# First FFN's start-up: loading and splitting of the four unfolded gate/up weight blocks, and the order of their matmuls

A Trainium2 kernel in Tile, reviewed for correctness before it was run.

## The reference

~~~python
import math
import jax, jax.numpy as jnp
from jax import lax
import numpy as np
D_MODEL = 1024
BATCH = 1
SEQ = 512
DEPTH = 2
HEAD_DIM = 64
A_HEADS = 4
DILATED_PATTERNS = ((128, 1), (512, 4), (2048, 16))
WIN_BLOCK = 64
B_HEADS = 8
MLA_Q_LORA = 384
MLA_KV_LORA = 256
MLA_NOPE = 64
MLA_ROPE = 32
MLA_V = 64
ROPE_THETA = 10000.0
C_HEADS = 4
DIFF_QK = 32
DIFF_V = 64
D_FF = 2816
QUERY_BLOCK = 128
EPS = 1e-6
NEG_INF = -1e30
A_COLS = 3 * A_HEADS * HEAD_DIM
B_COLS = MLA_Q_LORA + MLA_KV_LORA + MLA_ROPE
C_COLS = 2 * (C_HEADS * 2 * DIFF_QK) + C_HEADS * DIFF_V
N_IN = A_COLS + B_COLS + C_COLS
D_MIX = A_HEADS * HEAD_DIM + B_HEADS * MLA_V + C_HEADS * DIFF_V
kernel_name = "hybrid_dilated_mla_diff_macaron_encoder"
def rmsnorm(x, gain):
    xf = x.astype(jnp.float32)
    y = xf * lax.rsqrt(jnp.mean(xf * xf, axis=-1, keepdims=True) + EPS)
    return y.astype(x.dtype) * gain
def swiglu(h, w_gate, w_up, w_down):
    return (jax.nn.silu(h @ w_gate) * (h @ w_up)) @ w_down
def alibi_slopes():
    n = A_HEADS + C_HEADS
    s = jnp.asarray([2.0 ** (-8.0 * (i + 1) / n) for i in range(n)], dtype=jnp.float32)
    return s[0::2], s[1::2]
def rope(t, pos):
    half = t.shape[-1] // 2
    inv = ROPE_THETA ** (-jnp.arange(half, dtype=jnp.float32) / half)
    ang = pos.astype(jnp.float32)[..., None, None] * inv
    cos, sin = jnp.cos(ang), jnp.sin(ang)
    tf = t.astype(jnp.float32)
    t1, t2 = tf[..., :half], tf[..., half:]
    return jnp.concatenate([t1 * cos - t2 * sin, t2 * cos + t1 * sin], axis=-1).astype(t.dtype)
def dilated_branch(q, k, v, pos, slopes, dilation, radius):
    B, S, H, E = q.shape
    L = S // dilation
    def to_res(t):
        return t.reshape(B, L, dilation, H, E).transpose(0, 2, 3, 1, 4)
    qr, kr, vr = to_res(q), to_res(k), to_res(v)
    pr = pos.reshape(B, L, dilation).transpose(0, 2, 1)
    nb = -(-L // WIN_BLOCK)
    Lp = nb * WIN_BLOCK
    K = WIN_BLOCK + 2 * radius
    qr = jnp.pad(qr, ((0, 0), (0, 0), (0, 0), (0, Lp - L), (0, 0)))
    kpad = ((0, 0), (0, 0), (0, 0), (radius, radius + Lp - L), (0, 0))
    kr, vr = jnp.pad(kr, kpad), jnp.pad(vr, kpad)
    pq = jnp.pad(pr, ((0, 0), (0, 0), (0, Lp - L)))
    pk = jnp.pad(pr, ((0, 0), (0, 0), (radius, radius + Lp - L)))
    slab = jnp.arange(nb)[:, None] * WIN_BLOCK + jnp.arange(K)[None, :]
    ks = jnp.take(kr, slab, axis=3)
    vs = jnp.take(vr, slab, axis=3)
    pks = jnp.take(pk, slab, axis=2)
    qb = qr.reshape(B, dilation, H, nb, WIN_BLOCK, E)
    pqb = pq.reshape(B, dilation, nb, WIN_BLOCK)
    off = jnp.arange(K)[None, :] - radius - jnp.arange(WIN_BLOCK)[:, None]
    kabs = slab - radius
    valid = (jnp.abs(off) <= radius)[None] & ((kabs >= 0) & (kabs < L))[:, None, :]
    sc = jnp.einsum('bdhnqe,bdhnke->bdhnqk', qb, ks).astype(jnp.float32) * (E ** -0.5)
    dist = jnp.abs(pqb[..., :, None] - pks[..., None, :]).astype(jnp.float32)
    sc = sc - slopes[None, None, :, None, None, None] * dist[:, :, None]
    sc = jnp.where(valid, sc, NEG_INF)
    m = jnp.max(sc, axis=-1)
    p = jnp.exp(sc - m[..., None])
    s = jnp.sum(p, axis=-1)
    o = jnp.einsum('bdhnqk,bdhnke->bdhnqe', p, vs.astype(jnp.float32)) / s[..., None]
    o = o.reshape(B, dilation, H, Lp, E)[:, :, :, :L].transpose(0, 3, 1, 2, 4).reshape(B, S, H, E)
    m = m.reshape(B, dilation, H, Lp)[..., :L].transpose(0, 3, 1, 2).reshape(B, S, H)
    s = s.reshape(B, dilation, H, Lp)[..., :L].transpose(0, 3, 1, 2).reshape(B, S, H)
    return o, m, s
def dilated_attention(q, k, v, pos, slopes):
    outs = [dilated_branch(q, k, v, pos, slopes, d, w // 2 // d) for (w, d) in DILATED_PATTERNS]
    m_all = jnp.max(jnp.stack([m for (_, m, _) in outs]), axis=0)
    wts = [s * jnp.exp(m - m_all) for (_, m, s) in outs]
    num = sum(w[..., None] * o for w, (o, _, _) in zip(wts, outs))
    return num / sum(wts)[..., None]
def mla_attention(q, k, v):
    B, H, S, Dk = q.shape
    nq = S // QUERY_BLOCK
    scale = Dk ** -0.5
    qb = q.reshape(B, H, nq, QUERY_BLOCK, Dk).transpose(2, 0, 1, 3, 4)
    vf = v.astype(jnp.float32)
    def one(qi):
        sc = jnp.einsum('bhqe,bhke->bhqk', qi, k).astype(jnp.float32) * scale
        return jnp.einsum('bhqk,bhkv->bhqv', jax.nn.softmax(sc, axis=-1), vf)
    o = lax.map(one, qb)
    return o.transpose(1, 0, 3, 2, 4).reshape(B, S, H, v.shape[-1])
def diff_attention(q, k, v, pos, slopes, lam):
    B, H, _, S, E = q.shape
    nq = S // QUERY_BLOCK
    scale = E ** -0.5
    qb = q.reshape(B, H, 2, nq, QUERY_BLOCK, E).transpose(3, 0, 1, 2, 4, 5)
    pqb = pos.reshape(B, nq, QUERY_BLOCK).transpose(1, 0, 2)
    vf = v.astype(jnp.float32)
    def one(args):
        qi, pi = args
        sc = jnp.einsum('bhcqe,bhcke->bhcqk', qi, k).astype(jnp.float32) * scale
        dist = jnp.abs(pi[:, :, None] - pos[:, None, :]).astype(jnp.float32)
        sc = sc - slopes[None, :, None, None, None] * dist[:, None, None]
        a = jax.nn.softmax(sc, axis=-1)
        return jnp.einsum('bhqk,bhkv->bhqv', a[:, :, 0] - lam * a[:, :, 1], vf)
    o = lax.map(one, (qb, pqb))
    return o.transpose(1, 0, 3, 2, 4).reshape(B, S, H, v.shape[-1])
def token_mixing(h, pos, w_in, mla_q_norm, mla_w_uq, mla_kv_norm, mla_w_ukv,
                 lq1, lk1, lq2, lk2, diff_head_norm, w_out, layer_idx):
    B, S, _ = h.shape
    slopes_a, slopes_c = alibi_slopes()
    proj = h @ w_in
    a_part, b_part, c_part = jnp.split(proj, [A_COLS, A_COLS + B_COLS], axis=-1)
    qa, ka, va = [t.reshape(B, S, A_HEADS, HEAD_DIM) for t in jnp.split(a_part, 3, axis=-1)]
    out_a = dilated_attention(qa, ka, va, pos, slopes_a).astype(h.dtype)
    c_q, c_kv, k_pe = jnp.split(b_part, [MLA_Q_LORA, MLA_Q_LORA + MLA_KV_LORA], axis=-1)
    qfull = (rmsnorm(c_q, mla_q_norm) @ mla_w_uq).reshape(B, S, B_HEADS, MLA_NOPE + MLA_ROPE)
    q_b = jnp.concatenate([qfull[..., :MLA_NOPE], rope(qfull[..., MLA_NOPE:], pos)], axis=-1)
    kv = (rmsnorm(c_kv, mla_kv_norm) @ mla_w_ukv).reshape(B, S, B_HEADS, MLA_NOPE + MLA_V)
    k_rot = jnp.broadcast_to(rope(k_pe[:, :, None, :], pos), (B, S, B_HEADS, MLA_ROPE))
    k_b = jnp.concatenate([kv[..., :MLA_NOPE], k_rot], axis=-1)
    v_b = kv[..., MLA_NOPE:]
    out_b = mla_attention(q_b.transpose(0, 2, 1, 3), k_b.transpose(0, 2, 1, 3),
                          v_b.transpose(0, 2, 1, 3)).astype(h.dtype)
    nqk = C_HEADS * 2 * DIFF_QK
    q_c, k_c, v_c = jnp.split(c_part, [nqk, 2 * nqk], axis=-1)
    q_c = q_c.reshape(B, S, C_HEADS, 2, DIFF_QK).transpose(0, 2, 3, 1, 4)
    k_c = k_c.reshape(B, S, C_HEADS, 2, DIFF_QK).transpose(0, 2, 3, 1, 4)
    v_c = v_c.reshape(B, S, C_HEADS, DIFF_V).transpose(0, 2, 1, 3)
    lam_init = 0.8 - 0.6 * math.exp(-0.3 * layer_idx)
    lam = (jnp.exp(jnp.sum(lq1.astype(jnp.float32) * lk1.astype(jnp.float32)))
           - jnp.exp(jnp.sum(lq2.astype(jnp.float32) * lk2.astype(jnp.float32))) + lam_init)
    o_c = diff_attention(q_c, k_c, v_c, pos, slopes_c, lam).astype(h.dtype)
    out_c = rmsnorm(o_c, diff_head_norm) * (1.0 - lam_init)
    mixed = jnp.concatenate([out_a.reshape(B, S, -1), out_b.reshape(B, S, -1),
                             out_c.reshape(B, S, -1)], axis=-1)
    return mixed @ w_out
def setup_inputs(seed: int = 0) -> dict:
    key = jax.random.key(seed)
    ks = iter(jax.random.split(key, 32))
    f32 = jnp.float32
    def dense(shape, fan_in):
        return jax.random.normal(next(ks), shape, f32) * (fan_in ** -0.5)
    def gain(shape):
        return 1.0 + 0.02 * jax.random.normal(next(ks), shape, f32)
    return {
        "x": jax.random.normal(next(ks), (BATCH, SEQ, D_MODEL), f32),
        "positions": jnp.broadcast_to(jnp.arange(SEQ, dtype=jnp.int32), (BATCH, SEQ)),
        "ffn1_norm": gain((DEPTH, D_MODEL)),
        "ffn1_w_gate": dense((DEPTH, D_MODEL, D_FF), D_MODEL),
        "ffn1_w_up": dense((DEPTH, D_MODEL, D_FF), D_MODEL),
        "ffn1_w_down": dense((DEPTH, D_FF, D_MODEL), D_FF),
        "mix_norm": gain((DEPTH, D_MODEL)),
        "w_in": dense((DEPTH, D_MODEL, N_IN), D_MODEL),
        "mla_q_norm": gain((DEPTH, MLA_Q_LORA)),
        "mla_w_uq": dense((DEPTH, MLA_Q_LORA, B_HEADS * (MLA_NOPE + MLA_ROPE)), MLA_Q_LORA),
        "mla_kv_norm": gain((DEPTH, MLA_KV_LORA)),
        "mla_w_ukv": dense((DEPTH, MLA_KV_LORA, B_HEADS * (MLA_NOPE + MLA_V)), MLA_KV_LORA),
        "diff_lambda_q1": 0.1 * jax.random.normal(next(ks), (DEPTH, DIFF_QK), f32),
        "diff_lambda_k1": 0.1 * jax.random.normal(next(ks), (DEPTH, DIFF_QK), f32),
        "diff_lambda_q2": 0.1 * jax.random.normal(next(ks), (DEPTH, DIFF_QK), f32),
        "diff_lambda_k2": 0.1 * jax.random.normal(next(ks), (DEPTH, DIFF_QK), f32),
        "diff_head_norm": gain((DEPTH, DIFF_V)),
        "w_out": dense((DEPTH, D_MIX, D_MODEL), D_MIX),
        "ffn2_norm": gain((DEPTH, D_MODEL)),
        "ffn2_w_gate": dense((DEPTH, D_MODEL, D_FF), D_MODEL),
        "ffn2_w_up": dense((DEPTH, D_MODEL, D_FF), D_MODEL),
        "ffn2_w_down": dense((DEPTH, D_FF, D_MODEL), D_FF),
        "final_norm": gain((D_MODEL,)),
    }
def reference(x, positions, ffn1_norm, ffn1_w_gate, ffn1_w_up, ffn1_w_down, mix_norm, w_in,
              mla_q_norm, mla_w_uq, mla_kv_norm, mla_w_ukv, diff_lambda_q1, diff_lambda_k1,
              diff_lambda_q2, diff_lambda_k2, diff_head_norm, w_out, ffn2_norm, ffn2_w_gate,
              ffn2_w_up, ffn2_w_down, final_norm):
    for l in range(DEPTH):
        x = x + 0.5 * swiglu(rmsnorm(x, ffn1_norm[l]), ffn1_w_gate[l], ffn1_w_up[l], ffn1_w_down[l])
        x = x + token_mixing(rmsnorm(x, mix_norm[l]), positions, w_in[l], mla_q_norm[l], mla_w_uq[l],
                             mla_kv_norm[l], mla_w_ukv[l], diff_lambda_q1[l], diff_lambda_k1[l],
                             diff_lambda_q2[l], diff_lambda_k2[l], diff_head_norm[l], w_out[l], l)
        x = x + 0.5 * swiglu(rmsnorm(x, ffn2_norm[l]), ffn2_w_gate[l], ffn2_w_up[l], ffn2_w_down[l])
    return rmsnorm(x, final_norm)
_drawn_inputs = setup_inputs
def setup_inputs(seed=0):
    import zlib
    import numpy as np
    out = dict(_drawn_inputs(seed))
    spreads = {}
    factors = {'ffn1_norm': 4.17,
     'mix_norm': 2.944,
     'mla_q_norm': 8.0,
     'mla_kv_norm': 8.0,
     'diff_lambda_k2': 4.032,
     'diff_head_norm': 5.375,
     'ffn2_norm': 5.408,
     'final_norm': 2.741}
    for name, (base, spread) in spreads.items():
        noise = np.random.default_rng([zlib.crc32(name.encode()), seed]).standard_normal(out[name].shape)
        drawn = base * np.exp(spread * noise) if base else spread * noise
        out[name] = __import__('jax').numpy.asarray(drawn.astype(out[name].dtype))
    for name, factor in factors.items():
        out[name] = (out[name] * factor).astype(out[name].dtype)
    return out
~~~

## The kernel before

This version passed the check below.

Parts that the change does not touch are left out, as marked.

~~~python
import heapq
import math
from contextlib import ExitStack
from functools import partial
import numpy as np
import concourse.bass as bass
import concourse.tile as tile
from concourse import mybir
F32 = mybir.dt.float32
F32R = mybir.dt.float32r
I32 = mybir.dt.int32
AF = mybir.ActivationFunctionType
ALU = mybir.AluOpType
AX = mybir.AxisListType
P = 128
D = 1024
S = 512
DEPTH = 2
DFF = 2816
KD = D // P
QC = S // P
NJ = DFF // P
NH = (12, 10)
HD = KD // 2
HS = S // 2
EPS = 1e-6
CUT = 288
A_SLOPE = [2.0 ** -(2 * i + 1) for i in range(4)]
C_SLOPE = [2.0 ** -(2 * i + 2) for i in range(4)]
BIG = 3.0e38
G_F1, G_MIX, G_F2, G_FIN, G_Q, G_KV, G_DH = 0, 16, 32, 48, 56, 62, 66
NG = 68
C_ID, C_BONES, C_ONES, C_INV, C_SGN, C_CSC, C_ASC = 0, 128, 256, 384, 385, 386, 388
NCONST = 390
# ... lines 35 to 40 left out
class View:
    def __init__(self, base, box, shape, cuts, plain=True):
        self.base, self.box, self.shape, self.cuts, self.plain = base, box, shape, cuts, plain
    def __getitem__(self, idx):
# ... lines 45 to 64 left out
        return v
    def _same(self, cut, shape=None, plain=None):
        v = View(self.base, self.box, self.shape if shape is None else shape, self.cuts + [cut],
                 self.plain if plain is None else plain)
        if hasattr(self, "dims"):
            v.dims = self.dims
        return v
    def bitcast(self, dt):
        return self._same(lambda t: t.bitcast(dt))
    def rearrange(self, pattern, shape, **kw):
# ... lines 75 to 87 left out
class Rows:
    def __init__(self, n, tiles):
        self.n, self.tiles = n, tiles
    def __getitem__(self, idx):
# ... lines 92 to 105 left out
SETS = {AF.Silu: 1, AF.Exp: 2, AF.Ln: 2, AF.Sin: 3}
HOP = {("PE", "ACT"): 140, ("PE", "DVE"): 140, ("ACT", "DVE"): 70, ("DVE", "ACT"): 70, ("ACT", "PE"): 205, ("DVE", "PE"): 200,
       ("POOL", "PE"): 90, ("ACT", "POOL"): 155, ("DVE", "POOL"): 145, ("POOL", "ACT"): 15, ("POOL", "DVE"): 15}
class Recorder:
# ... lines 110 to 147 left out
    def add(self, eng, what, fn, args, kw, after):
# ... lines 149 to 175 left out
        for v in o.writes:
            inside = lambda box: all(y[0] <= x[0] and x[1] <= y[1] for x, y in zip(box, v.box))
            v.base.log = [e for e in v.base.log if not inside(e[1])] if v.plain else v.base.log
            v.base.log.append((o.idx, v.box, True))
        o.deps = deps
        self.ops.append(o)
        return o
    def spans(self):
        first, last = {}, {}
        for o in self.ops:
            for k, b in o.bases.items():
                first.setdefault(k, (o.idx, b))
                last[k] = o.idx
        load = {p: np.zeros(len(self.ops) + 1, np.int32) for p in self.sizes}
        for k, (i, b) in first.items():
            if b.pool in load:
                load[b.pool][i] += 1
                load[b.pool][last[k] + 1] -= 1
        return {p: np.cumsum(a) for p, a in load.items()}, {k: i for k, (i, b) in first.items()}, last
    def schedule(self):
        ops = self.ops
# ... lines 197 to 199 left out
        for o in ops:
            waits[o.idx] = len(o.deps)
            for i in o.deps:
                outs[i].append(o.idx)
        load, first, last = self.spans()
        engines = ["PE", "ACT", "DVE", "POOL", "DMA"]
        free_at = {e: 0.0 for e in engines}
# ... lines 207 to 222 left out
        while nleft:
            while releases and releases[0][0] <= t:
                _, k, pool, n = heapq.heappop(releases)
                room[pool] += 1
                spare[pool].append(n)
                load[pool][oldest:last[k] + 1] -= 1
            moved = True
            while moved:
                moved = False
                for e in engines:
# ... lines 233 to 236 left out
                    while q and len(put) < 96:
# ... lines 238 to 241 left out
                        if ok:
                            need = {}
                            for k, b in o.bases.items():
                                if k not in left and b.pool in room:
                                    need.setdefault(b.pool, []).append(first[k])
                            for p, fs in need.items():
                                f = max(fs)
# ... lines 249 to 251 left out
                        if ok:
                            pick = o
                            break
                        put.append(item)
                    for item in put:
                        heapq.heappush(q, item)
# ... lines 258 to 272 left out
                    nleft -= 1
                    order.append(o)
                    end = o.end + o.lat
                    for k, b in o.bases.items():
                        if k not in left:
                            left[k] = [b.users, 0.0]
                            if b.pool in room:
                                room[b.pool] -= 1
                                b.place = spare[b.pool].pop(0)
                                load[b.pool][oldest:first[k]] += 1
                        l = left[k]
                        l[0] -= 1
# ... lines 285 to 310 left out
    def issue(self):
        for o in self.schedule():
            for b in o.bases.values():
                if b.tile is None:
                    kw = {} if b.place is None else {"tag": f"{b.pool}{b.place}"}
                    b.tile = self.pools[b.pool].tile(b.shape, b.dtype, name=b.name, **kw)
# ... lines 317 to 328 left out
class Kern:
# ... lines 330 to 339 left out
    def slot(self, s, dt=F32, parts=P):
        return self.nc.tile("slots", [parts, S], dt, s)
    def pair(self, s):
        return self.slot(s + "h", F32R), self.slot(s + "l", F32R)
    def rows(self, s, shape, dt=F32R):
# ... lines 345 to 348 left out
        return Rows(n, [self.nc.tile("slots", [P, min(n, shape[1] - i)] + list(shape[2:]), dt, s)
                        for i in range(0, shape[1], n)])
    def bigt(self, s, shape, dt=F32):
        return self.nc.tile("big", shape, dt, s)
    def ps(self, s):
        return self.nc.tile("psum", [P, S], F32, s)
    def col(self, s, n=1):
        return self.nc.tile("small", [P, n], F32, s)
    def start(self, steps):
        self.running.append(steps)
    def tick(self):
        for g in list(self.running):
            if next(g, 1):
                self.running.remove(g)
    def ticking(self, steps):
        for _ in steps:
            self.tick()
    def settle(self):
        while self.running:
            self.tick()
    def stream(self, blocks):
        self.pieces = []
        self.loads = []
        for n, b in enumerate(blocks):
            at = len(self.pieces)
            if isinstance(b, tuple):
                bs = [[w[:, i // 2, HD * (i % 2):HD * (i % 2) + HD] for i in range(4)] for w in b]
                self.pieces += [(kind, b) for kind in "abcd" for b in bs]
                self.loads += [at + i for i in (0, 1, 4, 5, 2, 3, 6, 7)]
            else:
                self.pieces.append(("slow" if n in self.slow else "", b))
                self.loads.append(at)
        self.raw = {}
        self.halves = {}
        self.nload = self.nsplit = self.nget = 0
    def load_piece(self, n):
        nc = self.nc
        kind, b = self.pieces[n]
        if kind in ("", "slow"):
            t = self.rows("wr", b.shape, F32)
            for i, a in enumerate(t.tiles):
                nc.sync.dma_start(a, b[:, t.n * i:t.n * i + a.shape[1]])
            return t
        if kind == "d":
            return None
        t = self.rows("wr", (P, 2, HD, P), F32)
        if kind == "a":
            nc.sync.dma_start(t[:, 0], b[0])
            nc.sync.dma_start(t[:, 1], b[2])
            nc.gpsimd.dma_start(t[:, 1], b[0], accum_op=ALU.add)
        elif kind == "b":
            nc.sync.dma_start(t[:, 1], b[3])
        else:
            nc.sync.dma_start(t[:, 0], b[2])
            nc.gpsimd.dma_start(t[:, 0], b[3], accum_op=ALU.add)
            nc.sync.dma_start(t[:, 1], b[1])
        return t
    def split_piece(self, n):
        nc = self.nc
        kind = self.pieces[n][0]
        t = self.raw[n]
        if kind == "b":
            nc.vector.tensor_tensor(t[:, 0], self.raw[n + 2][:, 0], self.raw[n - 2][:, 0], ALU.add)
        elif kind == "d":
            t = self.rows("wr", (P, 1, HD, P), F32)
            nc.vector.tensor_tensor(t[:, 0], self.raw[n - 4][:, 0], self.raw[n - 2][:, 1], ALU.add)
        hi, lo = (Rows(t.n, [self.nc.tile("slots", a.shape, F32R, s) for a in t.tiles]) for s in ("wh", "wl"))
        for a, h, l in zip(t.tiles, hi.tiles, lo.tiles):
            nc.scalar.copy(h, a)
            (nc.gpsimd if kind == "slow" else nc.vector).tensor_tensor(l, a, h.bitcast(F32), ALU.subtract)
        self.halves[n] = (hi, lo)
    def advance(self, ahead=1):
        while self.nload < len(self.pieces):
            n = self.loads[self.nload]
            if self.nload >= self.nget + T["load" if self.pieces[n][0] in tuple("abcd") else "plainload"]:
                break
            if n not in self.raw:
                self.raw[n] = self.load_piece(n)
            self.nload += 1
        fold = self.pieces[self.nget][0] in tuple("abcd")
        while self.nsplit < len(self.pieces) and self.nsplit < self.nget + 1 + (T["split"] if fold else ahead):
            n = self.nsplit
            if n not in self.halves:
                kind = self.pieces[n][0]
                if any(m not in self.raw for m in ((n, n + 2) if kind == "b" else (n,))):
                    break
                self.split_piece(n)
            self.nsplit += 1
    def weight(self, ahead=1):
        self.advance(ahead)
        w = self.halves.pop(self.nget)
        self.raw.pop(self.nget - 6, None)
        self.nget += 1
        return w
    def mm3(self, ps, a, b, first, last, **kw):
        mm = partial(self.nc.tensor.matmul, **kw)
        mm(ps, a[0], b[0], start=first, stop=False)
        mm(ps, a[0], b[1], start=False, stop=False)
        mm(ps, a[1], b[0], start=False, stop=last)
# ... lines 448 to 471 left out
    def norm_split(self, nm, src, gain):
        nc = self.nc
        hi, lo = self.pair("xg")
        nc.scalar.activation(hi, src, AF.Copy, scale=gain)
        nm.xg.append((hi, lo))
        return lambda: nc.vector.scalar_tensor_tensor(lo, src, gain, hi.bitcast(F32), ALU.mult, ALU.subtract)
    def norm_fold(self, nm, src, gain, m):
        nc = self.nc
        left, right = slice(0, HS), slice(HS, S)
        g = self.slot("xg")
        nm.xg[m] = g
        nc.scalar.activation(g, src, AF.Copy, scale=gain)
        if m < HD:
            if nm.plain:
                b = [a[:, left] for a in nm.plain[m]]
            else:
                b = self.slot("b11", F32R)
# ... lines 489 to 491 left out
            yield
            if not nm.plain:
                nc.vector.tensor_tensor(b[1], g[:, left], b[0].bitcast(F32), ALU.subtract)
            nc.vector.tensor_tensor(t[:, left], g[:, left], g[:, right], ALU.subtract)
# ... lines 496 to 503 left out
            return
        m -= HD
        t, fac, g1 = nm.t[m], nm.fac[m], nm.xg[m]
        vh, vl = nm.plain[m + HD] if nm.plain else self.pair("v")
        if not nm.plain:
            nc.scalar.activation(vh, src, AF.Copy, scale=gain)
        t34 = self.slot("t34")
# ... lines 511 to 517 left out
        nc.scalar.copy(h, t34)
        if not nm.plain:
            nc.vector.tensor_tensor(vl, g, vh.bitcast(F32), ALU.subtract)
        yield
# ... lines 522 to 525 left out
    def new_norm(self, dim=D, table=False, fold=False):
        nm = Kern.Norm()
        nm.fold, nm.fac, nm.t, nm.plain, nm.n = fold, {}, {}, None, 0
        nm.xg, nm.acc, nm.r, nm.rc, nm.dim, nm.table = {} if fold else [], None, None, None, dim, table
        return nm
# ... lines 531 to 541 left out
        y = self.slot("y")
        nc.scalar.activation(y, ps, AF.Ln, scale=1.0 / dim)
        nc.scalar.activation(y, y, AF.Exp, scale=-0.5)
        yield
        t = self.slot("nt")
        nc.vector.scalar_tensor_tensor(t, y, -0.5, y, ALU.mult, ALU.mult)
        nc.vector.scalar_tensor_tensor(t, ps, 1.0 / dim, t, ALU.mult, ALU.mult)
        r = self.slot("r")
        nc.vector.scalar_tensor_tensor(r, t, 1.5, y, ALU.add, ALU.mult)
        return r
    def split_steps(self, src, s, scale=None, eng=None, into=None):
        hi, lo = into or (self.pair(s))
        nc = self.nc
        if scale is None:
            nc.scalar.copy(hi, src)
            yield
            (eng or nc.vector).tensor_tensor(lo, src, hi.bitcast(F32), ALU.subtract)
        else:
            nc.scalar.activation(hi, src, AF.Copy, scale=scale)
            yield
            nc.vector.scalar_tensor_tensor(lo, src, scale, hi.bitcast(F32), ALU.mult, ALU.subtract)
        return hi, lo
    def rcol_steps(self, nm):
        nc = self.nc
        while nm.r is None:
            yield
        yield
        yield
        ps = self.ps("rc")
        for t in range(QC):
            nc.tensor.transpose(ps[:, t:t + 1], nm.r[0:1, t * P:(t + 1) * P], self.ident[0:1, 0:1])
        yield
        c = self.col("rcol", 4)
        nc.vector.tensor_copy(c, ps[:, 0:QC])
        nm.rc = c
    def setup(self, blocks):
        nc, io = self.nc, self.io
        warm = self.slot("warm")
        nc.vector.memset(warm, 0.0)
        ps = self.ps("warm")
        for n in (S, S, P):
            nc.tensor.matmul(ps[:, 0:n], warm[:, 0:P], warm[:, 0:n], start=True, stop=True)
        self.gains = nc.tile("keep", [P, NG], F32, "gains")
        nm = self.new_norm(table=True, fold=True)
        self.stream(blocks)
        src = self.pieces[0][1]
        t, hi, lo = self.rows("wr", src.shape, F32), self.rows("wh", src.shape), self.rows("wl", src.shape)
        def part(i, c):
            a, h, l = (v.tiles[i][:, c] for v in (t, hi, lo))
            nc.sync.dma_start(a, src[:, HD * i + c.start:HD * i + c.stop])
            nc.scalar.copy(h, a)
            nc.vector.tensor_tensor(l, a, h.bitcast(F32), ALU.subtract)
        part(0, slice(0, 2))
        x = [self.slot("x") for _ in range(KD)]
        nm.plain = []
        for k in range(KD):
            nc.sync.dma_start(x[k], io["xT"][:, k, :])
            if k == 0:
                nc.sync.dma_start(self.gains, io["gains"])
            g = self.gains_cols(G_F1, k)
            xh, xl = self.pair("xg")
            nc.scalar.activation(xh, x[k], AF.Copy, scale=g)
            nc.vector.scalar_tensor_tensor(xl, x[k], g, xh.bitcast(F32), ALU.mult, ALU.subtract)
            nm.plain.append((xh, xl))
            if k == 0:
                part(0, slice(2, HD))
                part(1, slice(0, HD))
        self.raw[0], self.halves[0] = t, (hi, lo)
        cst = nc.tile("keep", [P, NCONST], F32, "cst")
        nc.sync.dma_start(cst, io["consts"])
        self.ident = cst[:, C_ID:C_ID + P]
        self.cst = cst
        rep = nc.tile("keep", [P, 256], F32R, "rep")
        nc.vector.tensor_copy(rep, cst[:, C_BONES:C_BONES + 256])
        self.bones = rep[:, 0:P]
        self.ones = rep[:, P:2 * P]
        for k in range(KD):
            self.start(self.norm_chunk(nm, x[k], None, k == KD - 1))
        def fold():
            for k in (0, 4, 1, 5, 2, 6, 3, 7):
                yield from self.norm_fold(nm, x[k], self.gains_cols(G_F1, k), k)
                yield
        self.start(fold())
        return nm
    def setup_angles(self):
        nc, io = self.nc, self.io
        cst = self.cst
        self.posr = nc.tile("keep", [P, S], I32, "posr")
        nc.sync.dma_start(self.posr, io["pos"].partition_broadcast(P))
        self.posc = nc.tile("keep", [P, QC], I32, "posc")
        nc.sync.dma_start(self.posc, io["posc"])
        ang = self.slot("ang")
        nc.vector.tensor_copy(ang, self.posr)
        nc.vector.tensor_scalar(ang, ang, cst[:, C_INV:C_INV + 1], None, ALU.mult)
        kk = self.slot("kk")
        magic = 1.5 * 2.0 ** 23
        nc.vector.tensor_scalar(kk, ang, 1.0 / (2 * math.pi), magic, ALU.mult, ALU.add)
        nc.vector.tensor_scalar(kk, kk, magic, None, ALU.subtract)
        c1 = 6.28125
        c2 = float(np.float32(np.floor((2 * math.pi - c1) * 2.0 ** 21) / 2.0 ** 21))
        c3 = 2 * math.pi - c1 - c2
        for c in (c1, c2, c3):
            nc.vector.scalar_tensor_tensor(ang, kk, -c, ang, ALU.mult, ALU.add)
        lim = 3.1415925
        nc.vector.tensor_scalar(ang, ang, lim, -lim, ALU.min, ALU.max)
        self.sinT = nc.tile("keep", [P, S], F32, "sinT")
        self.cosT = nc.tile("keep", [P, S], F32, "cosT")
        nc.scalar.activation(self.sinT, ang, AF.Sin)
        nc.vector.tensor_scalar(self.sinT, self.sinT, cst[:, C_SGN:C_SGN + 1], None, ALU.mult)
        nc.scalar.activation(kk, ang, AF.Sin, scale=0.5)
        nc.vector.tensor_tensor(kk, kk, kk, ALU.mult)
        nc.vector.tensor_scalar(self.cosT, kk, -2.0, 1.0, ALU.mult, ALU.add)
    def setup_bias(self, q):
# ... lines 655 to 661 left out
        t = nc.tile("dram", [P, S], F32, f"nd{q}")
        nc.sync.dma_start(t, nd)
        self.nd.append(t)
        for h in range(4):
            b = self.slot("bi")
            nc.sync.dma_start(b, self.io["lncm"][h, :, q, :])
            yield
            nc.vector.tensor_tensor(b, b, nd, ALU.add)
            t = nc.tile("dram", [P, S], F32, f"ba{h}_{q}")
            nc.sync.dma_start(t, b)
            self.ba[h].append(t)
    def setup_all(self):
        self.setup_angles()
# ... lines 675 to 677 left out
    def ffn_blocks(self, l, f):
        out = []
        for h, n in enumerate(NH):
            at = sum(NH[:h])
            for j in range(at, at + n, 2):
# ... lines 683 to 686 left out
        return out
    def product(self, ps, w, rhs, ks, first, last, i0=0):
        for k in ks:
            self.mm3(ps, (w[0][:, k - i0, :], w[1][:, k - i0, :]), rhs[k], k == first, k == last)
            if k % 2:
                self.tick()
    def folded(self, ps, ws, i, nm, fac, new):
        for n, w in enumerate(ws):
            for k in range(HD):
                while fac not in nm.fac.get(k, ()):
                    self.tick()
                self.mm3(ps[:, HS * n:HS * n + HS], (w[0][:, i, k, :], w[1][:, i, k, :]), nm.fac[k][fac],
                         new and n == k == 0, k == HD - 1, skip_group_check=not (new and n == 0))
            self.tick()
    def gate_up(self, nm, hi, lo, tiles, done):
        nc = self.nc
        r1, r7, r2 = (self.ps("gu") for _ in range(3))
        s1, s7, s2, ul, ur, tl = (self.slot(n) for n in ("s1", "s7", "s2", "u", "u", "t1"))
        two = lambda: [self.weight(), self.weight()]
        w = two()
        self.folded(r1, w, 0, nm, "11", True)
        nc.scalar.copy(s1, r1)
        self.folded(r7, w, 1, nm, "T3", True)
        nc.scalar.copy(s7, r7)
        w = two()
        self.folded(r1, w, 0, nm, "T2", False)
        nc.scalar.copy(s2, r1)
        self.folded(r7, w, 1, nm, "T4", False)
        nc.vector.tensor_tensor(ul, r7, s2, ALU.add)
        w = two()
        self.folded(r1, w, 0, nm, "T1", False)
        nc.vector.tensor_tensor(ur, r1, s7, ALU.add)
        self.folded(r2, w, 1, nm, "21", True)
        nc.vector.tensor_tensor(tl, r2, s1, ALU.add)
        w = two()
        self.folded(r1, w, 0, nm, "22", False)
        self.start(self.gate_steps(nm, (tl, r1), (ul, ur), hi, lo, tiles, done))
    def gate_steps(self, nm, t, u, hi, lo, tiles, done):
        nc = self.nc
        by_tile = lambda a: a.rearrange("p (j s) -> p j s", [P, 2, HS], j=2)
        while nm.r is None:
            yield
        tl, r1 = t
        tr = self.slot("t1")
        r = by_tile(nm.r)
        for h, (a, b) in reversed(list(enumerate(((tl, tl), (tr, r1))))):
            nc.vector.tensor_tensor(by_tile(a), by_tile(b), r[:, h:h + 1].broadcast_to([P, 2, HS]), ALU.mult)
        yield
        nc.scalar.activation(tl, tl, AF.Silu)
        nc.scalar.activation(tr, tr, AF.Silu)
        yield
        for h, a in enumerate((tl, tr)):
            nc.vector.scalar_tensor_tensor(a, u[h], -1.0, a, ALU.mult, ALU.mult)
        yield
        half = [slice(0, HS), slice(HS, S)]
        for h, a in enumerate((tl, tr)):
            nc.scalar.copy(hi[:, :, half[h]], by_tile(a))
        yield
        for h, a in enumerate((tl, tr)):
            nc.vector.tensor_tensor(lo[:, :, half[h]], by_tile(a), hi[:, :, half[h]].bitcast(F32), ALU.subtract)
        done.update(tiles)
    def gate_up_plain(self, nm, hi, lo):
        w = [self.weight()]
        pss = [self.ps("gu"), self.ps("gu")]
        self.product(pss[0], w[0], nm.plain, range(KD - 1), 0, KD - 1)
        w.append(self.weight())
        self.product(pss[1], w[1], nm.plain, range(KD - 1), 0, KD - 1)
        for g in range(2):
            self.product(pss[g], w[g], nm.plain, [KD - 1], 0, KD - 1)
        self.start(self.gate_steps_plain(nm, pss, hi, lo))
    def gate_steps_plain(self, nm, pss, hi, lo):
        nc = self.nc
        while nm.r is None:
            yield
        t = self.slot("t1")
        nc.vector.tensor_tensor(t, pss[0], nm.r, ALU.mult)
        yield
        nc.scalar.activation(t, t, AF.Silu)
        yield
        nc.vector.tensor_tensor(t, pss[1], t, ALU.mult)
        yield
        nc.scalar.copy(hi, t)
        yield
        nc.vector.tensor_tensor(lo, t, hi.bitcast(F32), ALU.subtract)
    def down_steps(self, nm, m, ps, x, after):
        nc = self.nc
        t = self.slot("dt")
        nc.vector.scalar_tensor_tensor(t, ps, 0.5, nm.r, ALU.mult, ALU.mult)
        nc.vector.tensor_tensor(x, x, t, ALU.add)
        if after is None:
            nc.sync.dma_start(self.xd[m], x)
            return
        self.x[m] = x
        yield
        yield from after(m)
    def ffn(self, nm, xs, after, task=None, final=None):
        nc = self.nc
        for half, nh in enumerate(NH):
            hh = [self.bigt("hh", [P, 4, S], F32R) for _ in range(3)]
            hl = [self.bigt("hl", [P, 4, S], F32R) for _ in range(3)]
            h = [(hh[k // 4][:, k % 4, :], hl[k // 4][:, k % 4, :]) for k in range(nh)]
            done = {0, 1} if nm.plain and half == 0 else set()
            for j in range(0, nh, 2):
                if j == 4 and task and half == 0:
                    self.start(slowly(task, 6))
                if nm.plain and half == j == 0:
                    self.gate_up_plain(nm, *h[0])
                    self.gate_up_plain(nm, *h[1])
                else:
                    self.gate_up(nm, hh[j // 4][:, j % 4:j % 4 + 2, :], hl[j // 4][:, j % 4:j % 4 + 2, :], (j, j + 1),
                                 done)
            if half == 1:
                nm.xg = nm.fac = nm.t = nm.plain = None
                xs = [self.xd[m] for m in range(KD)]
            x = {}
            def load_x(m):
                if m < KD:
                    x[m] = self.slot("x")
                    nc.sync.dma_start(x[m], xs[m])
            load_x(0)
            load_x(1)
            for m in range(KD):
                load_x(m + 2)
                if final and half == 1 and m == KD - 1:
                    self.x[m] = x[m]
                    final(h)
                    return
                ps = self.ps("dn")
                for c in range(0, nh, 4):
                    w = self.weight()
                    while not done.issuperset(range(c, min(c + 4, nh))):
                        self.tick()
                    self.product(ps, w, h, range(c, min(c + 4, nh)), 0, nh - 1, c)
                self.start(self.down_steps(nm, m, ps, x[m], after if half == 1 else None))
    def scores(self, terms, qc):
        ps = self.ps("sc")
        c = slice(qc * P, (qc + 1) * P)
        for i, (q, k) in enumerate(terms):
            self.nc.tensor.matmul(ps, q[:, c], k, start=i == 0, stop=i == len(terms) - 1)
        return ps
    def stack(self, s, parts):
        t = self.slot(s, F32R)
        n = 0
        for src in parts:
            m = src.shape[0]
            self.nc.sync.dma_start(t[n:n + m].bitcast(F32), src.bitcast(F32))
            n += m
        return t[0:n]
    def biased_max(self, ps, bias, scale):
        p, nm = self.slot("p"), self.col("nm")
        self.nc.vector.tensor_tensor_reduce(p, ps, bias, -scale, BIG, ALU.add, ALU.min, accum_out=nm)
        return p, p, nm, -1.0
    def plain_max(self, ps):
# ... lines 840 to 851 left out
    def turn(self, u, pt):
        nc = self.nc
        ps = self.ps("tr")
        for k in range(QC):
            c = slice(k * P, (k + 1) * P)
            nc.tensor.transpose(ps[:, c], u["p"][:, c], self.ident)
        c = slice(u["qc"] * P, (u["qc"] + 1) * P)
        u["t"] = (pt[0][:, :, c], pt[1][:, :, c], ps.rearrange("p (k c) -> p k c", [P, QC, P], k=QC))
    def turned_hi(self, u):
# ... lines 861 to 865 left out
    def weigh(self, v, par, pt, o, t, odd):
        nc = self.nc
        ps = self.ps("av")
        c = slice(odd * P, (odd + 1) * P)
        for j in range(2):
            for k in range(QC):
                nc.tensor.matmul(ps, v[:, par, k, c], pt[j][:, k, :], start=j + k == 0, stop=j == 1 and k == QC - 1)
        yield
        mine, other = (slice(64, 128), slice(0, 64)) if odd else (slice(0, 64), slice(64, 128))
        nc.scalar.copy(t[mine, :], ps[other, :])
        (nc.vector.tensor_copy if odd else nc.scalar.copy)(o[mine, :], ps[mine, :])
# ... lines 877 to 899 left out
    def project(self, nm, act, cols=P):
        w = self.weight()
        ps = self.ps("pj")
        for k in range(KD):
            self.mm3(ps[0:cols], (w[0][:, k, :], w[1][:, k, :]), nm.xg[k], k == 0, k == KD - 1)
            if k % 2:
                yield
# ... lines 907 to 928 left out
    def lam_steps(self, l, res):
        nc = self.nc
        lam_init = 0.8 - 0.6 * math.exp(-0.3 * l)
        lv = self.slot("lv")
        nc.sync.dma_start(lv[:, 0:128], self.io["lams"][l:l + 1, :].partition_broadcast(P))
        yield
        yield
# ... lines 936 to 948 left out
    def mix(self, l, nm, after):
# ... lines 950 to 984 left out
        def values(w, n, cols, t):
            ps = self.ps("pv")
            c = slice(t * P, (t + 1) * P)
            for k in range(KD):
                hi, lo = w[k // n]
                self.mm3(ps[:, 0:cols], (nm.xg[k][0][:, c], nm.xg[k][1][:, c]), (hi[:, k % n, :], lo[:, k % n, :]),
                         k == 0, k == KD - 1)
                if k % 3 == 2:
                    yield
            self.start(valued(ps, va if cols > 256 else vc, t))
        def valued(ps, v, t):
# ... lines 996 to 1000 left out
            if v is va and t == QC - 1:
# ... lines 1002 to 1008 left out
                bt["krot"] = yield from self.rope_steps(k, 32, "krot")
        w = [self.weight(), self.weight(0)]
        for t in range(QC):
            self.ticking(values(w, 4, 256, t))
        def fill():
# ... lines 1014 to 1016 left out
            yield from self.project(nm, stack_a(0, "k"))
            w = [self.weight(), self.weight(), self.weight(0)]
            for t in range(QC):
                yield from values(w, 3, 288, t)
# ... lines 1021 to 1024 left out
            self.start(self.rcol_steps(nkv))
            bt["wr"] = self.weight()
            for i in range(2):
                self.start(prep_rope(i))
# ... lines 1029 to 1032 left out
            nm.xg = nm.acc = None
            bt["wk"] = self.weight()
            bt["wq", 0] = self.weight(0)
            yield
            self.start(prep_pair(0))
            while bt["i"] < T["v"] or nkv.rc is None:
                yield
            bt["wv"] = self.weight(0)
            yield
            yield
# ... lines 1043 to 1047 left out
        def middle(u):
            rs = []
            for p, s in u["e"]:
                ri = self.col("ri")
                nc.vector.reciprocal(ri, s)
                rs.append(ri)
            p = u["p"] = u["e"][0][0]
            if len(rs) == 2:
                nc.vector.tensor_tensor(rs[1], rs[1], bt["nlam"], ALU.mult)
            u["no"] = bt["no"] = bt.get("no", -1) + 1
            stt = len(rs) == 2 and T["cstt"] and u["no"] % T["cstt"] == 0
            for (q, s), ri in list(zip(u["e"], rs))[stt:]:
                if len(rs) == 1 and T["psc"] and u["no"] % T["psc"] == 0:
                    nc.vector.tensor_scalar(q, q, ri, None, ALU.mult)
# ... lines 1062 to 1067 left out
        def head_a(h):
            def load(u):
                u["b"] = self.slot("bias")
                nc.sync.dma_start(u["b"], self.ba[h][u["qc"]])
            def front(u):
                terms = [(ab["q", h], ab["kh", h]), (ab["q", h], ab["kl", h])]
                u["e"] = [self.biased_max(self.scores(terms, u["qc"]), u["b"], A_SLOPE[h])]
            return load, front
        def head_c(h):
            pr, odd = divmod(h, 2)
            def load(u):
                u["b"] = self.slot("bias")
                nc.sync.dma_start(u["b"], self.nd[u["qc"]])
            def front(u):
                u["e"] = []
                for c in range(2):
                    terms = [(cb["q", 2 * h + c], cb["k", 2 * h + c])]
                    u["e"].append(self.biased_max(self.scores(terms, u["qc"]), u["b"], C_SLOPE[h]))
            return load, front
        def prep_v(t):
            if t == 0:
                bt["vb"] = [self.bigt("vb", [P, 2, QC, 256], F32R) for _ in range(2)]
            w = bt["wv"]
            c = slice(t * P, (t + 1) * P)
            ps = self.ps("pv")
            for k in range(2):
                self.mm3(ps, (nkv.xg[k][0][:, c], nkv.xg[k][1][:, c]), (w[0][:, k, :], w[1][:, k, :]), k == 0, k == 1)
            yield
            for i in range(2):
                yield from self.put_v(bt["vb"][i], t, ps[:, 256 * i:256 * i + 256], nkv.rc[:, t:t + 1])
        def prep_rope(t):
            if t == 0:
                bt["qrot"] = []
            w = bt["wr"]
            ps = self.ps("qr")
            for k in range(3):
                self.mm3(ps, (w[0][:, t, k, :], w[1][:, t, k, :]), nq.xg[k], k == 0, k == 2)
            yield
            while nq.r is None:
                yield
            qt = self.slot("qt")
            nc.vector.scalar_tensor_tensor(qt, ps, 96 ** -0.5, nq.r, ALU.mult, ALU.mult)
            bt["qrot"].append((yield from self.rope_steps(qt, P, "qrot")))
        def prep_pair(pr):
            wk, wq, qrot, krot = bt["wk"], bt["wq", pr // 2], bt["qrot"], bt["krot"]
            ps = self.ps("qn")
            for k in range(3):
                self.mm3(ps, (wq[0][:, pr % 2, k, :], wq[1][:, pr % 2, k, :]), nq.xg[k], k == 0, k == 2)
            yield
            while nq.r is None:
# ... lines 1118 to 1121 left out
            for k in range(2):
                self.mm3(ps, (wk[0][:, pr, k, :], wk[1][:, pr, k, :]), nkv.xg[k], k == 0, k == 1)
            yield
            while nkv.r is None:
# ... lines 1126 to 1135 left out
            for i in range(2):
                b = 64 * (pr % 2)
                for dst, src in ((qo[i][0:64], qe[i][64:128]), (ko[i][0:64], ke[i][64:128]),
                                 (qe[i][64:96], qrot[pr // 2][i][b:b + 32]),
                                 (qo[i][64:96], qrot[pr // 2][i][b + 32:b + 64]),
                                 (ke[i][64:96], krot[i][0:32]), (ko[i][64:96], krot[i][0:32])):
                    nc.sync.dma_start(dst.bitcast(F32), src.bitcast(F32))
            bt["qk", 2 * pr], bt["qk", 2 * pr + 1] = (qe, ke), (qo, ko)
        def head_b(h):
# ... lines 1145 to 1177 left out
        for kind, pr in pairs:
            hd = [{"a": head_a, "b": head_b, "c": head_c}[kind](2 * pr + odd) for odd in range(2)]
            for odd in range(2):
                for qc in range(QC):
                    units.append({"qc": qc, "head": hd[odd], "odd": odd, "pair": (kind, pr)})
        n = len(units)
        MO, EO, SO, LO = T["offs"]
# ... lines 1185 to 1247 left out
    def run(self):
# ... lines 1249 to 1257 left out
        self.xd = [nc.tile("dram", [P, S], F32, f"xd{k}") for k in range(KD)]
# ... lines 1259 to 1340 left out
T = {'load': 14, 'split': 4, 'plainload': 6, 'offs': (1, 3, 5, 6), 'fill': (3, 3, 3, 2, 2, 2, 1), 'v': 18, 'pairs': (22, 32, 40), 'tl': 1, 'po': 2, 'grp': 2, 'yst': 2, 'pool': (4, 5, 11, 17, 19, 21, 23, 25), 'cstt': 3, 'psc': 0, 'order': (0, 6, 1, 3, 7, 4, 2, 5)}
SIZES = {'slots': 75, 'big': 6, 'psum': 8, 'small': 24}
WINDOW = {'PE': 600, 'ACT': 250, 'DVE': 400, 'POOL': 1200, 'DMA': 250}
def emit(tc, io, out):
    with ExitStack() as ctx, tc.manual_schedule():
        pool = lambda name, bufs, **kw: ctx.enter_context(tc.tile_pool(name=name, bufs=bufs, **kw))
# ... lines 1347 to 1353 left out
def host_layout(inp):
# ... lines 1355 to 1360 left out
    a["posc"] = ca(pos.reshape(QC, P).T)
    def gu(w):
        return w.reshape(DEPTH, KD, P, NJ, P).transpose(0, 3, 2, 1, 4)
    a["wgu"] = ca(np.stack([np.stack([gu(f[n + "_w_gate"]), gu(f[n + "_w_up"])], axis=3)
# ... lines 1365 to 1406 left out
def kernel(**inputs):
# ... lines 1408 to 1411 left out
    for name, a in host_layout(inputs).items():
        arrays[f"in_{name}_dram"] = a
        io[name] = nc.dram_tensor(f"in_{name}_dram", a.shape, mybir.dt.from_np(a.dtype), kind="ExternalInput").ap()
    out = nc.dram_tensor("out_0_dram", (P, KD, S), F32, kind="ExternalOutput").ap()
# ... lines 1416 to 1421 left out
~~~

## The change

The kernel's opening should keep the tensor engine fed as the chunks of x arrive. Setup now loads and splits all four plain gate/up blocks itself, two k-rows at a time, interleaved with the x chunks, instead of preparing only the first block. `gate_up_plain` takes all four weights at once and runs k outermost over four PSUM tiles, so each arriving x chunk feeds four products. Two ticks per k keep the background norm and fold steps moving at the same overall rate as before.

~~~diff
--- before.py
+++ after.py
@@ -583,31 +583,33 @@
             nc.tensor.matmul(ps[:, 0:n], warm[:, 0:P], warm[:, 0:n], start=True, stop=True)
         self.gains = nc.tile("keep", [P, NG], F32, "gains")
         nm = self.new_norm(table=True, fold=True)
         self.stream(blocks)
-        src = self.pieces[0][1]
-        t, hi, lo = self.rows("wr", src.shape, F32), self.rows("wh", src.shape), self.rows("wl", src.shape)
-        def part(i, c):
-            a, h, l = (v.tiles[i][:, c] for v in (t, hi, lo))
-            nc.sync.dma_start(a, src[:, HD * i + c.start:HD * i + c.stop])
+        first = [self.pieces[i][1] for i in range(4)]
+        ws = [[self.rows(n, b.shape, dt) for n, dt in (("wr", F32), ("wh", F32R), ("wl", F32R))] for b in first]
+        def part(w, c):
+            a, h, l = (v.tiles[c // HD][:, c % HD:c % HD + 2] for v in ws[w])
+            nc.sync.dma_start(a, first[w][:, c:c + 2])
             nc.scalar.copy(h, a)
             nc.vector.tensor_tensor(l, a, h.bitcast(F32), ALU.subtract)
-        part(0, slice(0, 2))
         x = [self.slot("x") for _ in range(KD)]
         nm.plain = []
         for k in range(KD):
+            if k % 2 == 0:
+                part(0, k)
             nc.sync.dma_start(x[k], io["xT"][:, k, :])
             if k == 0:
                 nc.sync.dma_start(self.gains, io["gains"])
             g = self.gains_cols(G_F1, k)
             xh, xl = self.pair("xg")
             nc.scalar.activation(xh, x[k], AF.Copy, scale=g)
             nc.vector.scalar_tensor_tensor(xl, x[k], g, xh.bitcast(F32), ALU.mult, ALU.subtract)
             nm.plain.append((xh, xl))
-            if k == 0:
-                part(0, slice(2, HD))
-                part(1, slice(0, HD))
-        self.raw[0], self.halves[0] = t, (hi, lo)
+            if k % 2 == 0:
+                for w in range(1, 4):
+                    part(w, k)
+        for i, (t, hi, lo) in enumerate(ws):
+            self.raw[i], self.halves[i] = t, (hi, lo)
         cst = nc.tile("keep", [P, NCONST], F32, "cst")
         nc.sync.dma_start(cst, io["consts"])
         self.ident = cst[:, C_ID:C_ID + P]
         self.cst = cst
@@ -744,17 +746,18 @@
         yield
         for h, a in enumerate((tl, tr)):
             nc.vector.tensor_tensor(lo[:, :, half[h]], by_tile(a), hi[:, :, half[h]].bitcast(F32), ALU.subtract)
         done.update(tiles)
-    def gate_up_plain(self, nm, hi, lo):
-        w = [self.weight()]
-        pss = [self.ps("gu"), self.ps("gu")]
-        self.product(pss[0], w[0], nm.plain, range(KD - 1), 0, KD - 1)
-        w.append(self.weight())
-        self.product(pss[1], w[1], nm.plain, range(KD - 1), 0, KD - 1)
-        for g in range(2):
-            self.product(pss[g], w[g], nm.plain, [KD - 1], 0, KD - 1)
-        self.start(self.gate_steps_plain(nm, pss, hi, lo))
+    def gate_up_plain(self, nm, h):
+        ws = [self.weight() for _ in range(4)]
+        pss = [self.ps("gu") for _ in range(4)]
+        for k in range(KD):
+            for ps, w in zip(pss, ws):
+                self.mm3(ps, (w[0][:, k, :], w[1][:, k, :]), nm.plain[k], k == 0, k == KD - 1)
+            self.tick()
+            self.tick()
+        for j in range(2):
+            self.start(self.gate_steps_plain(nm, pss[2 * j:2 * j + 2], *h[j]))
     def gate_steps_plain(self, nm, pss, hi, lo):
         nc = self.nc
         while nm.r is None:
             yield
@@ -789,10 +792,9 @@
             for j in range(0, nh, 2):
                 if j == 4 and task and half == 0:
                     self.start(slowly(task, 6))
                 if nm.plain and half == j == 0:
-                    self.gate_up_plain(nm, *h[0])
-                    self.gate_up_plain(nm, *h[1])
+                    self.gate_up_plain(nm, h)
                 else:
                     self.gate_up(nm, hh[j // 4][:, j % 4:j % 4 + 2, :], hl[j // 4][:, j % 4:j % 4 + 2, :], (j, j + 1),
                                  done)
             if half == 1:
~~~

## The check

The check is the build for the chip, then a run in the instruction-level simulator with its race detector on. The run must end, and the outputs must be finite and agree with the reference within bounds. The ways it can end:

A. it passes
B. a data race: two accesses to the same memory (SBUF, PSUM or DRAM) that nothing orders, a PSUM bank conflict among them
C. a semaphore race: a wait that different increments can meet, or an increment or clear that is not ordered with a wait and can change what the wait sees
D. deadlock or hang: instructions wait on each other for ever, whether the build finds the cycle, the simulator stops, or the run times out
E. NaN or inf turns up in an output or on the way
F. wrong values: finite, but they differ from the reference by more than the check allows
G. a read of memory that was never written or still holds another tile's data, or an access out of bounds
H. the build refuses the kernel: no space, an operand or instruction that the hardware rules do not allow, or a check of the builder such as low-precision accumulation
I. the chip stops the program with an error

## The review, before the run

**Piece indices.** The old code called `gate_up_plain` twice. Each call took two weights and indexed k over 0..7, so pieces 0 to 3 are four plain `[P, 8, 128]` blocks in the order gate0, up0, gate1, up1. The new `pss[2 * j:2 * j + 2]` with `*h[j]` keeps that pairing. `gate_steps_plain` still sees gate in `pss[0]` and up in `pss[1]`.

**Part slicing.** `part(w, c)` is called with c = 0, 2, 4, 6. `c // HD` gives tiles 0, 0, 1, 1 and `c % HD` gives rows 0, 2, 0, 2. The DRAM slice `first[w][:, c:c + 2]` has the same `[P, 2, 128]` shape. Block 0 runs before each even x chunk and blocks 1 to 3 run after it, so 16 parts cover every row of `wr`, `wh` and `wl`. No row of `hi` or `lo` is read unwritten. The dtypes are F32, F32R and F32R as before, and the subtraction still reads `h.bitcast(F32)`.

**Stream state.** `raw` and `halves` are filled for 0..3, so `advance` skips both load and split for them. Four `weight()` calls raise `nget` to 4, the value the old code reached after its two calls. The load limit at `nget` = 3 is 17, and piece 4 is split when `nsplit < 5`; both match the old fourth call. `raw.pop(self.nget - 6, None)` touches nothing that is needed.

**PSUM.** Four full-bank `gu` tiles are open at once, plus the norm accumulator. The next `gate_up` uses three more, so at most eight of eight are live even if `nm.r` were late. The four interleaved groups sit in four different banks. By the Trainium skill's PSUM page, a group's first matmul clears written-bits only in its own bank, so one group's start cannot disturb another. Each group has one start (`k == 0`, first matmul) and one stop (`k == KD - 1`, third matmul). The order of the sum within a group is unchanged, so the numerics are too.

**Ticks.** The old pair of calls gave 3 + 3 + 1 + 1 ticks each, 16 in total. The new loop gives 8 × 2 = 16. `gate_steps_plain` now starts after all 16, but the first `gate_up` gives at least 14 more. Its two instances therefore read PSUM and write `h[0]` and `h[1]` long before the down product, which matters because `done` starts as `{0, 1}`.

**Slots, the least trusted place.** There are 75. Before the first tick in recorded order:
- x holds 8 and the plain pairs hold 16.
- `wh` and `wl` of four blocks hold 16, where the old code held 8 for two blocks.
- Thirteen fold pieces are loaded: six of the first tuple with 2 slots each plus two `d` with none, then a, a, c, c, b. That is 22.
- Piece 4's halves hold 4 and one of its raw tiles is dead, so about 65 in all.

The norm's temporaries for eight chunks and the first fold slots come on top. The recorded load may therefore touch or pass 75 during k = 0..3, about ten above the old code at that stage.

`schedule` issues out of order, and an early release lowers the load: `load[pool][oldest:last[k] + 1] -= 1`. The 96 plain matmuls need only x, the weights and four PSUM banks, and depend on no norm or fold step. They fit in the PE window of 600. They can run ahead and return 16 slots, 8 of them after k = 3, so a blocked norm step gets room. After that the state equals the old one at `nget` = 4. Trouble would need a step that stays blocked because no slot comes free, or a hidden assertion on recorded load.

**Races.** The recorder's boxes decide the order in which instructions are issued, and Tile adds the waits for the accesses that it sees. The parts write disjoint boxes of a tile, as the old code already did for block 0. Slot reuse goes through the same `place` release, which picks the tag, and Tile makes a new tile of a tag with one slot, as here, wait for the earlier tile's users, so no new unordered pair appears.

**Reuse of `wr`.** Each raw slice is last read by its own subtraction. Entries 0 to 3 in `raw` are never read again, since the folded kinds refer only to pieces 4 and up.

Chances: A 0.84, B 0.02, C 0.01, D 0.05, E 0.01, F 0.02, G 0.02, H 0.03, I 0.00.

Forecast: A.

## The result

The version passed the check. It also gave the right result on a Trainium2 chip.

## Which parts matter

Each of these was run through the same check:

- the change without its part at lines 598 to 598 (from `nc.sync.dma_start(x[k], io["xT"][:, k, :])`) of the kernel before: was refused by the build ("  line 1416, in kernel: with tile.TileContext(nc) as tc:")

## Why

**Every row of the four blocks is written before it is read.** `part(w, c)` runs with c = 0, 2, 4, 6. `c // HD` selects tiles 0, 0, 1, 1 and `c % HD` selects rows 0, 2, 0, 2, so no slice crosses a tile of four rows. The source `first[w][:, c:c + 2]` has the same two rows. Block 0 is covered by the call before each even x chunk, and blocks 1 to 3 by the loop after it.

The left-out run bears on this directly. The part at line 598 is the insertion in front of `nc.sync.dma_start(x[k], io["xT"][:, k, :])`, which is `if k % 2 == 0: part(0, k)`. Without it, nothing loads or splits block 0, yet `self.raw[i], self.halves[i] = t, (hi, lo)` still hands its tiles to the matmuls. The build refused that version. The printed text, `with tile.TileContext(nc) as tc:`, names no rule. Matmuls on never-written tiles are the likely reason, but the message does not say so.

**The stream state agrees with the setup.** `raw` and `halves` are filled for pieces 0 to 3, so `advance` neither loads nor splits them again. Four `weight()` calls bring `nget` to 4, where two calls of the old function left it. Registering fewer blocks would have made `advance` prepare the rest a second time, at the cost of slots (not run).

**Pairing.** The old code took pieces 0 and 1 for `h[0]` and pieces 2 and 3 for `h[1]`. The slice `pss[2 * j:2 * j + 2]` with `*h[j]` keeps this. Pairing accumulators 0 with 2 and 1 with 3 would have mixed the gates and ups of two tiles and given finite wrong values (not run).

**Four open PSUM groups.** `pss = [self.ps("gu") for _ in range(4)]` takes four `[P, S]` F32 tiles, each one 2 KiB bank. The start flag falls on the first matmul of `mm3` at `k == 0`, the stop flag on the last at `k == KD - 1`. The Trainium skill's page "PSUM — Partial Sum Buffer" says a starting matmul clears written-bits over its own bank only, so interleaving by k does not disturb the other sums. Two groups sharing a bank would have lost partial sums (not run). Within one group the order of additions is unchanged.

With the norm's accumulator and three banks of the next `gate_up`, eight are in use at most, which is what `SIZES` allows. The old code could reach the same count.

**Background steps.** The old pair of calls gave 16 ticks and the new loop gives 8 × 2 = 16. `gate_steps_plain` is started after them, and the 14 ticks in the next `gate_up`, one after each weight of its seven `folded` calls, drive it before the down product once `nm.r` is set. This matters because `done` begins as `{0, 1}` and does not guard those two tiles.

**Slots.** Preparing four blocks early raises the number of live `slots` tiles, of which there are 75. The pass shows that the build found a schedule. It does not show the peak or the margin, and parts of `schedule` are left out. Nor does anything shown say how much time the change saves.

## On a chip

The simulator fills never-written memory with NaN and follows PSUM's written-bits, while the PSUM skill page says data and written-bits persist from earlier kernels on a core in the same process, and a mistake in the accumulate flags gives wrong numbers with no error. The code starts each of the four groups with `start=first` at `k == 0`, and the reported right result on a Trainium2 chip agrees with that; run time on the chip is not shown.

## The review in hindsight

The forecast was right. The deciding steps were the row coverage ("16 parts cover every row of `wr`, `wh` and `wl`"), the pairing `pss[2 * j:2 * j + 2]` with `*h[j]`, and the count of `nget`. The left-out run supports the first: when block 0's calls are missing, the build refuses the kernel.

The slot count has a flaw. It charged two slots to each loaded "b" piece, but `load_piece` writes only `t[:, 1]` for that kind; `t[:, 0]` is first written in `split_piece`. Taking one slot per row of the folded shape, as the review did, three such pieces make 19 slots instead of 22, and about 62 in all instead of 65. The error is on the cautious side and changes nothing in the forecast.

The claim that the load "may therefore touch or pass 75" was never settled by arithmetic. It was closed by an argument about scheduling order, with parts of `schedule` left out. The pass agrees with it without showing the peak.

## What to carry to other kernels

When loads are split into pieces and moved among other loops, list every piece index against every row that a consumer reads; here leaving out all of block 0's calls was enough for the build to refuse the kernel. When matmul groups are interleaved, check that each has its own PSUM bank and exactly one start, or that groups sharing a bank and quadrant use disjoint columns and only the first matmul issued there starts, since on trn2 a starting matmul clears the written-bits of its whole bank in the quadrants it writes. When preparation moves earlier, recount the live slots and banks at the new peak as well as at the end of the phase.
